# A change to a kernel

A Trainium2 kernel in raw Bass for eight cores. Each change is traced through the code before it is run; then its result is given, and at the end why.

## The reference

~~~python
import math
import jax, jax.numpy as jnp
from jax import lax
import numpy as np
D_MODEL = 1024
BATCH = 8
SEQ = 4096
DEPTH = 1
DEC_BATCH = 2
DEC_SEQ = 16384
PAST_LEN = 128
ATTN_WIDTH = D_MODEL // 2
CONV_WIDTH = D_MODEL - ATTN_WIDTH
HEAD_DIM = 64
N_ATTN_HEADS = ATTN_WIDTH // HEAD_DIM
ATTN_CONFIGS = ((128, 1), (512, 4), (2048, 16))
BLK = 64
CONV_K = 3
D_FF = ((int(math.ceil(8 * D_MODEL / 3)) + 255) // 256) * 256
IN_WIDTH = 3 * ATTN_WIDTH + 3 * CONV_WIDTH
ALPHA = (2.0 * DEPTH) ** 0.25
BETA = (8.0 * DEPTH) ** -0.25
LN_EPS = 1e-5
NEG = -1e30
kernel_name = "hymba_dilated_attn_shortconv_deepnorm_encoder"
def _alibi_slopes():
    return jnp.asarray(np.array([2.0 ** (-8.0 * (h + 1) / N_ATTN_HEADS) for h in range(N_ATTN_HEADS)], dtype=np.float32))
def _layernorm(x, g, b):
    xf = x.astype(jnp.float32)
    mu = jnp.mean(xf, axis=-1, keepdims=True)
    var = jnp.mean(jnp.square(xf - mu), axis=-1, keepdims=True)
    y = (xf - mu) * lax.rsqrt(var + LN_EPS) * g.astype(jnp.float32) + b.astype(jnp.float32)
    return y.astype(x.dtype)
def _rmsnorm(x, g):
    xf = x.astype(jnp.float32)
    y = xf * lax.rsqrt(jnp.mean(jnp.square(xf), axis=-1, keepdims=True) + LN_EPS) * g.astype(jnp.float32)
    return y.astype(x.dtype)
def _dilated_band_attention(q, k, v, window, dilation, slopes):
    B, S, H, Dh = q.shape
    d = dilation
    half = window // (2 * d)
    n = S // d
    nb = -(-n // BLK)
    n_pad = nb * BLK
    def to_sub(t):
        return t.reshape(B, n, d, H, Dh).transpose(0, 2, 1, 3, 4)
    qs = jnp.pad(to_sub(q), ((0, 0), (0, 0), (0, n_pad - n), (0, 0), (0, 0)))
    qs = qs.reshape(B, d, nb, BLK, H, Dh)
    pad_kv = ((0, 0), (0, 0), (BLK, n_pad - n + BLK), (0, 0), (0, 0))
    kp = jnp.pad(to_sub(k), pad_kv)
    vp = jnp.pad(to_sub(v), pad_kv)
    kb = jnp.concatenate([kp[:, :, o:o + n_pad].reshape(B, d, nb, BLK, H, Dh) for o in (0, BLK, 2 * BLK)], axis=3)
    vb = jnp.concatenate([vp[:, :, o:o + n_pad].reshape(B, d, nb, BLK, H, Dh) for o in (0, BLK, 2 * BLK)], axis=3)
    s = jnp.einsum('bdnqhc,bdnkhc->bdnhqk', qs, kb, preferred_element_type=jnp.float32) * (1.0 / math.sqrt(Dh))
    qi = jnp.arange(nb)[:, None] * BLK + jnp.arange(BLK)[None, :]
    kj = jnp.arange(nb)[:, None] * BLK - BLK + jnp.arange(3 * BLK)[None, :]
    rel = jnp.abs(qi[:, :, None] - kj[:, None, :])
    valid = ((kj >= 0) & (kj < n))[:, None, :] & (rel <= half)
    dist = (rel * d).astype(jnp.float32)
    bias = -slopes[None, :, None, None] * dist[:, None]
    s = jnp.where(valid[:, None], s + bias, NEG)
    m = jnp.max(s, axis=-1, keepdims=True)
    p = jnp.exp(s - m)
    den = jnp.sum(p, axis=-1, keepdims=True)
    lse = (m + jnp.log(den))[..., 0]
    o = jnp.einsum('bdnhqk,bdnkhc->bdnqhc', p / den, vb.astype(jnp.float32))
    o = o.reshape(B, d, n_pad, H, Dh)[:, :, :n].transpose(0, 2, 1, 3, 4).reshape(B, S, H, Dh)
    lse = lse.transpose(0, 1, 2, 4, 3).reshape(B, d, n_pad, H)[:, :, :n].transpose(0, 2, 1, 3).reshape(B, S, H)
    return o, lse
def _mixed_dilated_attention(q, k, v):
    slopes = _alibi_slopes()
    outs, lses = [], []
    for window, dilation in ATTN_CONFIGS:
        o, l = _dilated_band_attention(q, k, v, window, dilation, slopes)
        outs.append(o)
        lses.append(l)
    w = jax.nn.softmax(jnp.stack(lses, axis=-1), axis=-1)
    o = sum(outs[i] * w[..., i:i + 1] for i in range(len(ATTN_CONFIGS)))
    return o.astype(q.dtype)
def _short_conv(u, gate_b, gate_c, conv_w):
    h = gate_c * u
    hp = jnp.pad(h, ((0, 0), (1, 1), (0, 0)))
    c = conv_w[0] * hp[:, :-2] + conv_w[1] * hp[:, 1:-1] + conv_w[2] * hp[:, 2:]
    return gate_b * c
def _layer(x, w_in, conv_w, g_attn, g_conv, w_o, ln1_g, ln1_b, w_gate, w_up, w_down, ln2_g, ln2_b):
    B, S, _ = x.shape
    p = x @ w_in
    A = ATTN_WIDTH
    C = CONV_WIDTH
    q = p[..., 0:A].reshape(B, S, N_ATTN_HEADS, HEAD_DIM)
    k = p[..., A:2 * A].reshape(B, S, N_ATTN_HEADS, HEAD_DIM)
    v = p[..., 2 * A:3 * A].reshape(B, S, N_ATTN_HEADS, HEAD_DIM)
    u = p[..., 3 * A:3 * A + C]
    gate_b = p[..., 3 * A + C:3 * A + 2 * C]
    gate_c = p[..., 3 * A + 2 * C:3 * A + 3 * C]
    attn = _mixed_dilated_attention(q, k, v).reshape(B, S, A)
    conv = _short_conv(u, gate_b, gate_c, conv_w)
    mix = jnp.concatenate([_rmsnorm(attn, g_attn), _rmsnorm(conv, g_conv)], axis=-1) @ w_o
    x = _layernorm(ALPHA * x + mix, ln1_g, ln1_b)
    ffn = (jax.nn.silu(x @ w_gate) * (x @ w_up)) @ w_down
    x = _layernorm(ALPHA * x + ffn, ln2_g, ln2_b)
    return x
def setup_inputs(seed: int = 0) -> dict:
    key = jax.random.key(seed)
    ks = jax.random.split(key, 16)
    f32 = jnp.float32
    nrm = lambda k, s: jax.random.normal(k, s, dtype=f32)
    return {
        "x_prompt": nrm(ks[0], (BATCH, SEQ, D_MODEL)),
        "x_sample": nrm(ks[1], (DEC_BATCH, DEC_SEQ, D_MODEL)),
        "w_in": nrm(ks[2], (D_MODEL, IN_WIDTH)) * D_MODEL ** -0.5,
        "conv_w": nrm(ks[3], (CONV_K, CONV_WIDTH)) * CONV_K ** -0.5,
        "g_attn": 1.0 + 0.02 * nrm(ks[4], (ATTN_WIDTH,)),
        "g_conv": 1.0 + 0.02 * nrm(ks[5], (CONV_WIDTH,)),
        "w_o": nrm(ks[6], (D_MODEL, D_MODEL)) * (D_MODEL ** -0.5) * BETA,
        "ln1_g": 1.0 + 0.02 * nrm(ks[7], (D_MODEL,)),
        "ln1_b": 0.02 * nrm(ks[8], (D_MODEL,)),
        "w_gate": nrm(ks[9], (D_MODEL, D_FF)) * D_MODEL ** -0.5,
        "w_up": nrm(ks[10], (D_MODEL, D_FF)) * D_MODEL ** -0.5,
        "w_down": nrm(ks[11], (D_FF, D_MODEL)) * (D_FF ** -0.5) * BETA,
        "ln2_g": 1.0 + 0.02 * nrm(ks[12], (D_MODEL,)),
        "ln2_b": 0.02 * nrm(ks[13], (D_MODEL,)),
    }
def reference(x_prompt, x_sample, w_in, conv_w, g_attn, g_conv, w_o, ln1_g, ln1_b, w_gate, w_up, w_down, ln2_g, ln2_b):
    y_prompt = x_prompt
    y_sample = x_sample
    for _ in range(DEPTH):
        y_prompt = _layer(y_prompt, w_in, conv_w, g_attn, g_conv, w_o, ln1_g, ln1_b, w_gate, w_up, w_down, ln2_g, ln2_b)
        y_sample = _layer(y_sample, w_in, conv_w, g_attn, g_conv, w_o, ln1_g, ln1_b, w_gate, w_up, w_down, ln2_g, ln2_b)
    return (y_prompt, y_sample)
~~~

## The kernel

This version passes the check below. Parts that the changes do not touch are left out, as marked.

~~~python
import math
from contextlib import ExitStack
import numpy as np
import concourse.bass as bass
import concourse.mybir as mybir
from concourse.bass_utils import run_bass_kernel_spmd
F32 = mybir.dt.float32
BF16 = mybir.dt.bfloat16
ALU = mybir.AluOpType
AF = mybir.ActivationFunctionType
D = 1024
DFF = 2816
NF = DFF // 128
NOWN = 8192
WIN = 6144
HALO = 1024
ALPHA = 2.0 ** 0.25
LN_EPS = 1e-5
NEGB = -30000.0
NMB = 117
# ... lines 21 to 24 left out
        self.eng = eng
# ... lines 26 to 31 left out
class Prog:
    ENGS = ("tensor", "vector", "scalar", "gpsimd", "sync")
    def __init__(self, nc, es, dma_keys):
# ... lines 35 to 39 left out
        self.esem = {e: es.enter_context(nc.semaphore("pe_" + e)) for e in self.ENGS}
        self.dsem = {k: es.enter_context(nc.semaphore("dq_%d" % i)) for i, k in enumerate(dma_keys)}
# ... lines 42 to 47 left out
    def op(self, eng, fn, reads=(), writes=(), dma=None):
        o = _Op(eng, fn)
        deps = []
        for r in reads:
            w = self.last_w.get(r)
            if w is not None:
                deps.append(w)
        for wk in writes:
            w = self.last_w.get(wk)
            if w is not None:
                deps.append(w)
            deps.extend(self.readers.get(wk, ()))
        if self.barrier_deps[eng]:
            deps.extend(self.barrier_deps[eng])
            self.barrier_deps[eng] = []
        seen = set()
        for d in deps:
            if id(d) in seen:
                continue
            seen.add(id(d))
            if d.dma_key is None and d.eng == "tensor" and eng == "tensor" and dma is None:
                continue
            o.deps.append(d)
            d.signal = True
        if dma is not None:
            o.dma_key = dma
            self.dma_counts[dma] += 1
            o.dma_ord = self.dma_counts[dma]
            o.signal = True
            self.last_dma[dma] = o
        self.pending[eng].append(o)
        self.last_op[eng] = o
        for r in reads:
            self.readers.setdefault(r, []).append(o)
        for wk in writes:
            self.last_w[wk] = o
            self.readers[wk] = []
        self.nops += 1
        return o
    def flush(self, final=False):
# ... lines 88 to 102 left out
        def run(en, eng):
            waited = self.waited[en]
            for o in pend[en]:
                need = {}
                for d in o.deps:
                    if d.dma_key is not None:
                        key, val, sem = ("d", d.dma_key), 16 * d.dma_ord, dsem[d.dma_key]
                    else:
                        key, val, sem = ("e", d.eng), d.ordinal, esem[d.eng]
# ... lines 112 to 114 left out
                for key, (val, sem) in need.items():
# ... lines 116 to 118 left out
                    eng.wait_ge(sem, val)
# ... lines 120 to 122 left out
                elif o.signal:
                    inst.then_inc(esem[o.eng], 1)
            if final:
                for k, n in self.dma_counts.items():
                    if n and waited.get(("d", k), 0) < 16 * n and en in ("sync",):
                        eng.wait_ge(dsem[k], 16 * n)
# ... lines 129 to 148 left out
        for e in self.ENGS:
            self.barrier_deps[e] = list(bar)
def sl(start, n, step=1):
    return slice(start, start + (n - 1) * step + 1, step)
def build_nc(phases=("1a", "1b", "2"), dbg=False):
    SK = "ExternalOutput" if dbg else "Internal"
    nc = bass.Bass("TRN2", target_bir_lowering=False)
    dt = nc.dram_tensor
    xo = dt("xo", [NOWN, D], F32, kind="ExternalInput").ap()
    xh = dt("xh", [2 * HALO, D], F32, kind="ExternalInput").ap()
    mb_d = dt("mb", [128, 2 * NMB], F32, kind="ExternalInput").ap()
    etab_d = dt("etab", [128, 3 * 4 * 512], F32, kind="ExternalInput").ap()
    ident_d = dt("ident", [128, 128], F32, kind="ExternalInput").ap()
    w_in_d = dt("w_in", [D, 3 * D], F32, kind="ExternalInput").ap()
    w_o_d = dt("w_o", [D, D], F32, kind="ExternalInput").ap()
    w_gate_d = dt("w_gate", [D, DFF], F32, kind="ExternalInput").ap()
    w_up_d = dt("w_up", [D, DFF], F32, kind="ExternalInput").ap()
    w_down_d = dt("w_down", [DFF, D], F32, kind="ExternalInput").ap()
    cw_d = dt("cw", [128, 12], F32, kind="ExternalInput").ap()
    gcol_d = dt("gcol", [128, 8], F32, kind="ExternalInput").ap()
    lnp_d = dt("lnp", [128, 4 * D], F32, kind="ExternalInput").ap()
    lncol_d = dt("lncol", [128, 16], F32, kind="ExternalInput").ap()
    yo = dt("yo", [NOWN, D], F32, kind="ExternalOutput").ap()
    qs = dt("qs", [4, 128, NOWN], BF16, kind=SK).ap()
    ks = dt("ks", [4, 128, 2 * WIN], BF16, kind=SK).ap()
    vs = dt("vs", [4, 128, 2 * WIN], BF16, kind=SK).ap()
    ys = dt("ys", [4, 128, NOWN], BF16, kind=SK).ap()
# ... lines 176 to 186 stand in the diff
        identb = top.enter_context(nc.sbuf_tensor("identb", [128, 128], BF16))
        mbt = top.enter_context(nc.sbuf_tensor("mbt", [128, 2 * NMB], F32))
        cwt = top.enter_context(nc.sbuf_tensor("cwt", [128, 12], F32))
        gct = top.enter_context(nc.sbuf_tensor("gct", [128, 8], F32))
        lnc = top.enter_context(nc.sbuf_tensor("lnc", [128, 16], F32))
        def PS(b):
            return ("ps", b)
        P.op("sync", lambda e: e.dma_start(out=identf[:], in_=ident_d), writes=["identf"], dma="c_id")
        P.op("sync", lambda e: e.dma_start(out=mbt[:], in_=mb_d), writes=["mbt"], dma="c_mb")
        P.op("sync", lambda e: e.dma_start(out=cwt[:], in_=cw_d), writes=["cwt"], dma="c_cw")
        P.op("sync", lambda e: e.dma_start(out=gct[:], in_=gcol_d), writes=["gct"], dma="c_gc")
        P.op("sync", lambda e: e.dma_start(out=lnc[:], in_=lncol_d), writes=["lnc"], dma="c_lc")
        P.op("vector", lambda e: e.tensor_copy(out=identb[:], in_=identf[:]), reads=["identf"], writes=["identb"])
        with ExitStack() as s1:
          if "1a" in phases:
            sb = lambda name, shape, dtp: s1.enter_context(nc.sbuf_tensor("a_" + name, shape, dtp))
            ps = [s1.enter_context(nc.psum_tensor("psa%d" % i, [128, 512], F32)) for i in range(8)]
            win = sb("win", [128, 8, 3 * D], BF16)
            xt = [sb("xt%d" % i, [128, D], F32) for i in range(8)]
# ... lines 206 to 214 left out
            for cb in (1, 2, 0, 5, 3, 4):
                P.op("gpsimd", (lambda cb: lambda e: e.dma_start(out=win[:, :, cb * 512:(cb + 1) * 512], in_=w_in_d[:, cb * 512:(cb + 1) * 512].rearrange("(k p) n -> p k n", p=128)))(cb),
                     writes=[("win", cb), "win_ser"], dma="c_win")
            for f in range(NF if "nowgu" not in phases else 0):
                for g, wsrc in enumerate((w_gate_d, w_up_d)):
                    src = wsrc[:, f * 128:(f + 1) * 128].rearrange("(k p) n -> p k n", p=128)
                    dst = wgu[f, :, g * 1024:(g + 1) * 1024].rearrange("p (k n) -> p k n", k=8)
# ... lines 222 to 229 left out
            cnt = {"xt": 0, "st": 0, "tpb": 0, "pjb": 0, "gcs": 0, "yst": 0, "alt": 0}
# ... lines 231 to 236 left out
            def conv_finalize(c, n, slot_h, slot_g):
# ... lines 238 to 254 left out
                g0 = c * 4096 + (n - 2) * 512
# ... lines 256 to 272 left out
            def xload(ti):
                if ti >= len(all_tiles):
                    return
                c_, n_ = all_tiles[ti]
                src_, r0_ = tile_src(c_, n_)
                for tt in range(4):
                    xs = (ti * 4 + tt) % 8
# ... lines 280 to 284 left out
            for c in range(2 if "notiles" not in phases else 0):
# ... lines 286 to 293 left out
                for n in tiles:
                    own = 2 <= n <= 9
                    if own:
                        src, r0 = xo, c * 4096 + (n - 2) * 512
                    elif n < 2:
                        src, r0 = xh, n * 512
                    else:
                        src, r0 = xh, HALO + (n - 10) * 512
# ... lines 302 to 304 left out
                    for tt in range(4):
                        xs = (ti * 4 + tt) % 8
# ... lines 307 to 324 left out
                    for kind, j in groups:
# ... lines 326 to 334 left out
                        if kind == "q":
                            dst = qs[j, :, c * 4096 + (n - 2) * 512: c * 4096 + (n - 1) * 512]
                        elif kind == "k":
                            dst = ks[j, :, c * WIN + n * 512: c * WIN + (n + 1) * 512]
                        else:
                            dst = vs[j, :, c * WIN + n * 512: c * WIN + (n + 1) * 512]
                        P.op("sync", (lambda dst, ss: lambda e: e.dma_start(out=dst, in_=st[ss][:]))(dst, ss),
                             reads=[("st", ss)], dma="st%d" % ss)
                    if need_uc:
                        for j in range(4):
# ... lines 345 to 354 left out
                            bu = 2 + cnt["pjb"] % 6
                            cnt["pjb"] += 1
                            col0 = 1536 + j * 128
                            for k in range(8):
                                P.op("tensor", (lambda b, k, col0, xTs: lambda e: e.matmul(ps[b][:, :], lhsT=win[:, k, col0:col0 + 128], rhs=xT[xTs][:, k, :], start=(k == 0), stop=(k == 7)))(bu, k, col0, xTs),
                                     reads=[("win", col0 // 512)] + [("xT", xTs, t_, k // 4) for t_ in range(4)], writes=[PS(bu)])
                            P.op("vector", (lambda hs, j, b, gsl: lambda e: e.tensor_tensor(out=hb[hs][:, j, 1:513], in0=ps[b][:, :], in1=gcs[gsl][:], op=ALU.mult))(hs, j, bu, gsl),
                                 reads=[("gcs", gsl)], writes=[PS(bu), ("hb", hs, j)])
                            if own:
                                bg = 2 + cnt["pjb"] % 6
                                cnt["pjb"] += 1
                                col0 = 2048 + j * 128
                                for k in range(8):
                                    P.op("tensor", (lambda b, k, col0, xTs: lambda e: e.matmul(ps[b][:, :], lhsT=win[:, k, col0:col0 + 128], rhs=xT[xTs][:, k, :], start=(k == 0), stop=(k == 7)))(bg, k, col0, xTs),
                                         reads=[("win", col0 // 512)] + [("xT", xTs, t_, k // 4) for t_ in range(4)], writes=[PS(bg)])
                                P.op("scalar", (lambda gs, j, b: lambda e: e.activation(out=gbb[gs][:, j, :], in_=ps[b][:, :], func=AF.Copy))(gs, j, bg),
                                     writes=[PS(bg), ("gbb", gs, j)])
                        hkeys = [("hb", hs, j) for j in range(4)]
                        if prev_h is not None and prev_h[0] == n - 1:
# ... lines 374 to 376 left out
                            P.op("vector", (lambda hs, ph: lambda e: e.tensor_copy(out=hb[ph][:, :, 513:514], in_=hb[hs][:, :, 1:2]))(hs, ph),
                                 reads=hkeys, writes=[("hbg", ph)])
                            if 2 <= n - 1 <= 9:
                                conv_finalize(c, n - 1, ph, (n - 1) % 2)
                        else:
                            P.op("vector", (lambda hs: lambda e: e.memset(hb[hs][:, :, 0:1], 0.0))(hs), writes=[("hbg", hs)])
                        prev_h = (n, hs)
                        if c == 0 and n == 9:
# ... lines 385 to 390 stand in the diff
            ps = [None] * 8
            for i in (0, 1, 4, 5, 6, 7):
                ps[i] = s2.enter_context(nc.psum_tensor("psb%d" % i, [128, 512], F32))
            psb16 = {i: s2.enter_context(nc.psum_tensor("psh%d" % i, [128, 1024], BF16)) for i in (2, 3)}
            et = sb("et", [128, 3 * 4, 2, 256], BF16)
            Qp = [sb("Qp%d" % i, [128, 2, 4096], BF16) for i in range(2)]
            Kp = [sb("Kp%d" % i, [128, WIN], BF16) for i in range(2)]
# ... lines 398 to 403 left out
            P.op("gpsimd", lambda e: e.dma_start(out=et[:].rearrange("p a h n -> p (a h n)"), in_=etab_d), writes=["et"], dma="c_et")
# ... lines 405 to 409 left out
            bsmall = "bsmall" in phases
# ... lines 411 to 478 left out
            def back(u, U):
                vsl, psl = u % 8, u % 8
                c0, N, jj, ntile, d, Q, q0, di = U["c0"], U["N"], U["jj"], U["ntile"], U["d"], U["Q"], U["q0"], U["di"]
                for h2, pacc in ((0, U["pa"]), (1, U["pb"])):
                    P.op("tensor", (lambda pacc, h2, vsl, psl, c0, N, jj, ntile: lambda e: e.matmul(
                        ps[pacc][:, c0:c0 + N], lhsT=Va[vsl][:, h2 * 128:(h2 + 1) * 128], rhs=PT[psl][:, h2, 0:N],
                        start=(jj == 0), stop=(jj == ntile - 1), skip_group_check=True))(pacc, h2, vsl, psl, c0, N, jj, ntile),
                        reads=[("Va", vsl), ("VaO", vsl), ("PT", psl)], writes=[PS(pacc)])
                if U["last_of_blk"]:
                    for h2, pacc in ((0, U["pa"]), (1, U["pb"])):
                        if di == 0:
                            P.op("vector", (lambda h2, pacc, q0, Q, d: lambda e: e.tensor_copy(out=acc[h2][:, sl(q0, Q, d)], in_=ps[pacc][:, 0:Q]))(h2, pacc, q0, Q, d),
                                 writes=[PS(pacc), ("acc", h2)])
                        else:
                            P.op("vector", (lambda h2, pacc, q0, Q, d: lambda e: e.tensor_tensor(out=acc[h2][:, sl(q0, Q, d)], in0=ps[pacc][:, 0:Q], in1=acc[h2][:, sl(q0, Q, d)], op=ALU.add))(h2, pacc, q0, Q, d),
                                 writes=[PS(pacc), ("acc", h2)])
                if U["last_of_hp"]:
                    c, hp = U["c"], U["hp"]
                    asl = U["lp"]
                    for cc in range(4):
                        csl = slice(cc * 1024, (cc + 1) * 1024)
                        P.op("scalar", (lambda csl: lambda e: e.activation(out=rec[0:64, :], in_=acc[0][64:128, csl], func=AF.Ln))(csl), reads=[("acc", 0)], writes=["recA"])
                        P.op("scalar", lambda e: e.activation(out=rec[0:64, :], in_=rec[0:64, :], func=AF.Exp, scale=-1.0), writes=["recA"])
                        P.op("vector", (lambda asl, csl: lambda e: e.tensor_tensor(out=At[asl][0:64, csl], in0=acc[0][0:64, csl], in1=rec[0:64, :], op=ALU.mult))(asl, csl),
                             reads=[("acc", 0), "recA"], writes=[("At", asl)])
                        P.op("scalar", (lambda csl: lambda e: e.activation(out=rec[64:128, :], in_=acc[1][0:64, csl], func=AF.Ln))(csl), reads=[("acc", 1)], writes=["recB"])
                        P.op("scalar", lambda e: e.activation(out=rec[64:128, :], in_=rec[64:128, :], func=AF.Exp, scale=-1.0), writes=["recB"])
                        P.op("vector", (lambda asl, csl: lambda e: e.tensor_tensor(out=At[asl][64:128, csl], in0=acc[1][64:128, csl], in1=rec[64:128, :], op=ALU.mult))(asl, csl),
                             reads=[("acc", 1), "recB"], writes=[("At", asl)])
                    P.op("sync", (lambda asl, hp, c: lambda e: e.dma_start(out=ats[hp, :, c * 4096:(c + 1) * 4096], in_=At[asl][:]))(asl, hp, c),
                         reads=[("At", asl)], dma="at%d" % asl)
            SKEW = 4
            for i in range(len(units) + SKEW):
                if i < len(units):
                    front(i, units[i])
# ... lines 514 to 557 stand in the diff
            def tick():
                for it_ in deferred:
                    it_[0] -= 1
                due = [it_ for it_ in deferred if it_[0] <= 0]
# ... lines 562 to 729 stand in the diff
        P.flush(final=True)
    return nc
def _etab():
    slopes = np.array([2.0 ** (-8.0 * (h + 1) / 8) for h in range(8)], dtype=np.float64)
    a = np.arange(128)[:, None]
    b = np.arange(256)[None, :]
    band = ((b - a) >= 0) & ((b - a) <= 128)
# ... lines 737 to 743 left out
def _maskbias(valid):
    mb = np.zeros((128, 2 * NMB), dtype=np.float32)
    a = np.arange(128)
    for c in range(2):
        col = c * NMB
        for d, (k00, ntile) in zip(CFG, ((960, 33), (192, 9), (0, 3))):
            for r in range(d):
                for j in range(ntile):
                    w = (k00 + 128 * j + a) * d + r
                    mb[:, col] = np.where(valid[c][w], 0.0, NEGB)
                    col += 1
        assert col == (c + 1) * NMB
    return mb
_NC_CACHE = {}
def kernel(x_prompt, x_sample, w_in, conv_w, g_attn, g_conv, w_o, ln1_g, ln1_b, w_gate, w_up, w_down, ln2_g, ln2_b):
# ... lines 759 to 763 left out
    cw = f32(np.asarray(conv_w).reshape(3, 4, 128).transpose(2, 1, 0).reshape(128, 12))
    gcol = f32(np.concatenate([np.asarray(g_attn), np.asarray(g_conv)]).reshape(8, 128).T)
    lnp = f32(np.broadcast_to(np.stack([np.asarray(ln1_g), np.asarray(ln1_b), np.asarray(ln2_g), np.asarray(ln2_b)]).reshape(1, 4 * D), (128, 4 * D)))
# ... lines 767 to 770 left out
    for c in range(8):
        s, qd = c // 4, c % 4
        own0 = 4096 * qd
        xo = np.concatenate([x_prompt[c], x_sample[s, own0:own0 + 4096]], axis=0)
# ... lines 775 to 792 left out
    for c in range(8):
        yo = np.asarray(res.results[c]["yo"], dtype=np.float32)
# ... lines 795 to 798 left out
~~~

## The check

Each version is built for the chip and then run in the instruction-level simulator with its race detector on. The run must end, and the outputs must be finite and agree with the reference within bounds. A version can fail by a data race, a semaphore race, a deadlock, NaN or inf, wrong values, a read of memory that it has not written, or a refusal by the build. The simulator fills memory that was never written with NaN and refuses most reads of bytes that still belong to an earlier tile.

## Change 1, to the kernel above

~~~diff
--- before.py
+++ after.py
@@ -176,11 +176,11 @@
     ats = dt("ats", [4, 128, NOWN], BF16, kind=SK).ap()
     wgu = dt("wgu", [NF, 128, 2 * 8 * 128], BF16, kind=SK).ap()
     dma_keys = (["xt%d" % i for i in range(8)] + ["st%d" % i for i in range(12)] + ["yst0", "yst1", "zero"]
-                + ["c_%s" % n for n in ("mb", "et", "id", "cw", "gc", "ln", "win", "wo", "wo2", "wd", "lc")]
+                + ["c_%s" % n for n in ("mb", "et", "id", "cw", "gc", "ln", "win", "wo", "wo2", "lc")]
                 + ["wgu_c%d" % i for i in range(4)]
                 + ["ld_q0", "ld_q1", "ld_k0", "ld_k1", "ld_v0", "ld_v1", "at0", "at1"]
-                + ["a2_0", "a2_1", "y2_0", "y2_1", "x2_0", "x2_1", "x2_2", "x2_3", "wr0", "wr1", "wr2", "wr3",
-                   "o2_0", "o2_1"])
+                + ["a2_0", "y2_0", "x2_0", "x2_1", "x2_2", "wr0", "wr1", "wr2", "wr3",
+                   "o2_0", "o2_1"] + ["c_wd%d" % i for i in range(NF // 2)])
     with ExitStack() as top:
         P = Prog(nc, top, dma_keys)
         identf = top.enter_context(nc.sbuf_tensor("identf", [128, 128], F32))
@@ -385,6 +385,15 @@
                             P.op("vector", (lambda hs: lambda e: e.memset(hb[hs][:, :, 513:514], 0.0))(hs), writes=[("hbg", hs)])
                             conv_finalize(c, 9, hs, 9 % 2)
             P.flush()
+        wo = top.enter_context(nc.sbuf_tensor("c_wo", [128, 8, D], BF16))
+        wr = [top.enter_context(nc.sbuf_tensor("c_wr%d" % i, [128, 2, 8, 128], BF16)) for i in range(4)]
+        sw = ExitStack()
+        wos = [sw.enter_context(nc.sbuf_tensor("c_wos%d" % i, [128, D], F32)) for i in range(2)]
+        for j in range(8):
+            P.op("sync", (lambda j: lambda e: e.dma_start(out=wos[j % 2][:], in_=w_o_d[j * 128:(j + 1) * 128, :]))(j), writes=[("wos", j % 2)], dma="c_wo" if j % 2 == 0 else "c_wo2")
+            P.op("vector", (lambda j: lambda e: e.tensor_scalar(out=wo[:, j, :], in0=wos[j % 2][:], scalar1=gct[:, j:j + 1], scalar2=None, op0=ALU.mult))(j), reads=[("wos", j % 2), "gct"], writes=[("wo", j)])
+        for i in range(4):
+            P.op("sync", (lambda i: lambda e: e.dma_start(out=wr[i][:].rearrange("p g k n -> p (g k n)"), in_=wgu[i, :, :]))(i), writes=[("wr", i)], dma="wr%d" % i)
         with ExitStack() as s2:
           if "1b" in phases:
             sb = lambda name, shape, dtp: s2.enter_context(nc.sbuf_tensor("b_" + name, shape, dtp))
@@ -514,44 +523,46 @@
                 if i - SKEW >= 0:
                     back(i - SKEW, units[i - SKEW])
             P.flush()
+        sw.close()
         with ExitStack() as s3:
-          if "2" in phases:
             sb = lambda name, shape, dtp: s3.enter_context(nc.sbuf_tensor("c_" + name, shape, dtp))
-            ps = [s3.enter_context(nc.psum_tensor("psc%d" % i, [128, 512], F32)) for i in range(8)]
+            NPAIR = 4
+            pp = [s3.enter_context(nc.psum_tensor("psc%d" % i, [128, 2, 512], F32)) for i in range(NPAIR)]
             wd = sb("wd", [128, NF, D], BF16)
-            wo = sb("wo", [128, 8, D], BF16)
             lnp = sb("lnp", [128, 4, D], F32)
-            wr = [sb("wr%d" % i, [128, 2, 8, 128], BF16) for i in range(4)]
-            A2 = [sb("A2_%d" % i, [128, 4, 512], BF16) for i in range(2)]
-            Y2 = [sb("Y2_%d" % i, [128, 4, 512], BF16) for i in range(2)]
-            sq = sb("sq", [128, 8, 512], BF16)
+            A2 = sb("A2", [128, 4, 512], BF16)
+            Y2 = sb("Y2", [128, 4, 512], BF16)
+            sqA = sb("sqA", [128, 4, 512], BF16)
+            sqB = sb("sqB", [128, 4, 512], BF16)
             ones = sb("ones", [128, 2], BF16)
+            mhalf = sb("mhalf", [128, 8], F32)
             x2 = [sb("x2_%d" % i, [128, D], F32) for i in range(3)]
-            x1 = sb("x1", [128, 6, D], F32)
+            NX1 = 7
+            x1 = [sb("x1_%d" % i, [128, D], F32) for i in range(NX1)]
+            x1b = [sb("x1b%d" % i, [128, D], BF16) for i in range(3)]
             zb = sb("zb", [128, D], F32)
             zb2 = sb("zb2", [128, D], F32)
-            wof = zb2
             x1T = sb("x1T", [128, 8, 512], BF16)
             hT = sb("hT", [128, NF, 512], BF16)
             sg = [sb("sg%d" % i, [128, 512], F32) for i in range(2)]
             ob = [sb("ob%d" % i, [128, D], F32) for i in range(2)]
-            rs = sb("rs", [128, 8], F32)
+            rs = [sb("rs%d" % i, [128, 8], F32) for i in range(2)]
             stats = [sb("stats%d" % i, [128, 2, 6], F32) for i in range(2)]
             mv = [sb("mv%d" % i, [128, 2], F32) for i in range(2)]
-            sc = [sb("sc%d" % i, [128, 4], F32) for i in range(2)]
+            sc = [sb("sc%d" % i, [128, 2], F32) for i in range(2)]
+            EPS1 = LN_EPS / (ALPHA * ALPHA)
+            NB = NOWN // 512
+            cnt = {"pair": 0, "x2": 0, "ob": 0}
+            def next_pair():
+                i = cnt["pair"] % NPAIR
+                cnt["pair"] += 1
+                return i
+            def mm(out, lhsT, rhs, start, stop, reads, writes):
+                P.op("tensor", lambda e: e.matmul(out, lhsT=lhsT, rhs=rhs, start=start, stop=stop), reads=reads, writes=writes)
+            def load(dst, src, writes, dma, eng="sync"):
+                P.op(eng, lambda e: e.dma_start(out=dst, in_=src), writes=writes, dma=dma)
             P.op("vector", lambda e: e.memset(ones[:], 1.0), writes=["ones"])
-            def phase2_setup_rest():
-                for j in range(8):
-                    stg, skeys = (zb, [("zb", 0), ("zb", 1)]) if j % 2 == 0 else (zb2, [("zb2", 0), ("zb2", 1)])
-                    P.op("sync", (lambda j, stg: lambda e: e.dma_start(out=stg[:], in_=w_o_d[j * 128:(j + 1) * 128, :]))(j, stg), writes=skeys, dma="c_wo" if j % 2 == 0 else "c_wo2")
-                    P.op("vector", (lambda j, stg: lambda e: e.tensor_scalar(out=wo[:, j, :], in0=stg[:], scalar1=gct[:, j:j + 1], scalar2=None, op0=ALU.mult))(j, stg),
-                         reads=skeys + ["gct"], writes=[("wo", j)])
-                P.op("sync", lambda e: e.dma_start(out=lnp[:].rearrange("p a n -> p (a n)"), in_=lnp_d), writes=["lnp"], dma="c_ln")
-                for f0 in range(0, NF, 2):
-                    P.op("gpsimd", (lambda f0: lambda e: e.dma_start(out=wd[:, f0:f0 + 2, :], in_=w_down_d[f0 * 128:(f0 + 2) * 128, :].rearrange("(f p) n -> p f n", p=128)))(f0),
-                         writes=["wd"], dma="c_wd")
-            cnt = {"x2": 0, "wr": 0, "gb": 0, "db": 0, "ob": 0, "alt": 0}
-            EPS1 = LN_EPS / (ALPHA * ALPHA)
+            P.op("vector", lambda e: e.memset(mhalf[:], -0.5), writes=["mhalf"])
             deferred = []
             def defer(n, fn):
                 deferred.append([n, fn])
@@ -562,168 +573,151 @@
                 for it_ in due:
                     deferred.remove(it_)
                     it_[1]()
-            def layernorm(src, dst, gi, eps, src_keys, dst_key, gb_eng, si, apply_gb=True, pre=None, post=None, delay=0):
+            def ln_stats(src, src_keys, eps, si):
                 st_, mv_, sc_ = stats[si], mv[si], sc[si]
                 kk = lambda n: (n, si)
-                def stage_a():
-                    if pre is not None:
-                        pre()
-                    for hh in range(2):
-                        P.op("vector", (lambda hh: lambda e: e.bn_stats(out=st_[:, hh, :], in_=src[:, hh * 512:(hh + 1) * 512]))(hh),
-                             reads=src_keys, writes=[kk("stats%d" % hh)])
-                    P.op("vector", lambda e: e.bn_aggr(out=mv_[:], in_=st_[:].rearrange("p a s -> p (a s)")), reads=[kk("stats0"), kk("stats1")], writes=[kk("mv")])
-                    P.op("vector", lambda e: e.tensor_scalar(out=sc_[:, 0:1], in0=mv_[:, 1:2], scalar1=eps, scalar2=None, op0=ALU.add), reads=[kk("mv")], writes=[kk("sc0")])
-                def stage_b():
-                    P.op("scalar", lambda e: e.activation(out=sc_[:, 1:2], in_=sc_[:, 0:1], func=AF.Sqrt), reads=[kk("sc0")], writes=[kk("sc1")])
-                def stage_c():
-                    P.op("vector", lambda e: e.reciprocal(out=sc_[:, 2:3], in_=sc_[:, 1:2]), reads=[kk("sc1")], writes=[kk("sc2")])
-                    P.op("vector", lambda e: e.scalar_tensor_tensor(out=sc_[:, 3:4], in0=mv_[:, 0:1], scalar=-1.0, in1=sc_[:, 2:3], op0=ALU.mult, op1=ALU.mult), reads=[kk("mv"), kk("sc2")], writes=[kk("sc3")])
-                    P.op("vector", lambda e: e.tensor_scalar(out=dst, in0=src, scalar1=sc_[:, 2:3], scalar2=sc_[:, 3:4], op0=ALU.mult, op1=ALU.add), reads=[kk("sc2"), kk("sc3")] + list(src_keys), writes=[dst_key])
-                    if apply_gb:
-                        P.op(gb_eng, lambda e: e.tensor_tensor(out=dst, in0=dst, in1=lnp[:, gi, :], op=ALU.mult), reads=["lnp"], writes=[dst_key])
-                        P.op(gb_eng, lambda e: e.tensor_tensor(out=dst, in0=dst, in1=lnp[:, gi + 1, :], op=ALU.add), reads=["lnp"], writes=[dst_key])
-                    if post is not None:
-                        post()
-                if delay < 0:
-                    stage_a(); stage_b(); stage_c()
-                else:
-                    if delay == 0:
-                        stage_a()
-                    else:
-                        defer(delay, stage_a)
-                    defer(delay + 1, stage_b)
-                    defer(delay + 2, stage_c)
-            NB = NOWN // 512 if "p2small" not in phases else 2
+                for hh in range(2):
+                    P.op("vector", (lambda hh: lambda e: e.bn_stats(out=st_[:, hh, :], in_=src[:, hh * 512:(hh + 1) * 512]))(hh), reads=src_keys, writes=[kk("stats%d" % hh)])
+                P.op("vector", lambda e: e.bn_aggr(out=mv_[:], in_=st_[:].rearrange("p a s -> p (a s)")), reads=[kk("stats0"), kk("stats1")], writes=[kk("mv")])
+                P.op("vector", lambda e: e.tensor_scalar(out=sc_[:, 0:1], in0=mv_[:, 1:2], scalar1=eps, scalar2=None, op0=ALU.add), reads=[kk("mv")], writes=[kk("sc0")])
+                P.op("gpsimd", lambda e: e.tensor_tensor(out=sc_[:, 1:2], in0=sc_[:, 0:1], in1=mhalf[:, 0:1], op=ALU.pow), reads=[kk("sc0"), "mhalf"], writes=[kk("sc1")])
+            def ln_apply(dst, dst_key, src, src_keys, gi, si):
+                mv_, sc_ = mv[si], sc[si]
+                kk = lambda n: (n, si)
+                P.op("vector", lambda e: e.tensor_scalar(out=dst, in0=src, scalar1=mv_[:, 0:1], scalar2=sc_[:, 1:2], op0=ALU.subtract, op1=ALU.mult), reads=[kk("mv"), kk("sc1")] + src_keys, writes=[dst_key])
+                P.op("gpsimd", lambda e: e.tensor_tensor(out=dst, in0=dst, in1=lnp[:, gi, :], op=ALU.mult), reads=["lnp"], writes=[dst_key])
+                P.op("gpsimd", lambda e: e.tensor_tensor(out=dst, in0=dst, in1=lnp[:, gi + 1, :], op=ALU.add), reads=["lnp"], writes=[dst_key])
+            def front_load(tb):
+                g0 = tb * 512
+                for j in range(4):
+                    load(A2[:, j, :], ats[j, :, g0:g0 + 512], ["A2"], "a2_0")
+                    load(Y2[:, j, :], ys[j, :, g0:g0 + 512], ["Y2"], "y2_0")
+            def x2_load(tb, tt):
+                g, xs = tb * 512 + tt * 128, (tb * 4 + tt) % 3
+                load(x2[xs][:], xo[g:g + 128, :], [("x2", xs)], "x2_%d" % xs)
+            def front_sq(tb):
+                P.op("scalar", lambda e: e.activation(out=sqA[:], in_=A2[:], func=AF.Square), reads=["A2"], writes=["sqA"])
+                P.op("gpsimd", lambda e: e.tensor_tensor(out=sqB[:], in0=Y2[:], in1=Y2[:], op=ALU.mult), reads=["Y2"], writes=["sqB"])
+            def front_ssq(tb):
+                pi, ri = next_pair(), tb % 2
+                for tt in range(4):
+                    for ab, s_, k_ in ((0, sqA, "sqA"), (1, sqB, "sqB")):
+                        for j in range(4):
+                            mm(pp[pi][:, 0, tt * 2 + ab:tt * 2 + ab + 1], s_[:, j, tt * 128:(tt + 1) * 128], ones[:, 0:1], j == 0, j == 3, [k_, "ones"], [PS((pi, 0))])
+                P.op("vector", lambda e: e.tensor_scalar(out=rs[ri][:], in0=pp[pi][:, 0, 0:8], scalar1=ALPHA * ALPHA / 512.0, scalar2=LN_EPS * ALPHA * ALPHA, op0=ALU.mult, op1=ALU.add), writes=[PS((pi, 0)), ("rs", ri)])
+                P.op("gpsimd", lambda e: e.tensor_tensor(out=rs[ri][:], in0=rs[ri][:], in1=mhalf[:], op=ALU.pow), reads=["mhalf"], writes=[("rs", ri)])
+            def front_mix(tb, tt):
+                xs, xsl, ri = (tb * 4 + tt) % 3, (tb * 4 + tt) % NX1, tb % 2
+                for half in range(2):
+                    pi = next_pair()
+                    hsl = slice(half * 512, (half + 1) * 512)
+                    for ab, s_, k_ in ((0, A2, "A2"), (1, Y2, "Y2")):
+                        for j in range(4):
+                            mm(pp[pi][:, ab, :], s_[:, j, tt * 128:(tt + 1) * 128], wo[:, ab * 4 + j, hsl], j == 0, j == 3, [k_, ("wo", ab * 4 + j)], [PS((pi, ab))])
+                    P.op("vector", (lambda pi, hsl: lambda e: e.scalar_tensor_tensor(out=zb[:, hsl], in0=pp[pi][:, 0, :], scalar=rs[ri][:, 2 * tt:2 * tt + 1], in1=x2[xs][:, hsl], op0=ALU.mult, op1=ALU.add))(pi, hsl), reads=[("rs", ri), ("x2", xs)], writes=[PS((pi, 0)), ("zb", half)])
+                    P.op("vector", (lambda pi, hsl: lambda e: e.scalar_tensor_tensor(out=zb[:, hsl], in0=pp[pi][:, 1, :], scalar=rs[ri][:, 2 * tt + 1:2 * tt + 2], in1=zb[:, hsl], op0=ALU.mult, op1=ALU.add))(pi, hsl), reads=[("rs", ri)], writes=[PS((pi, 1)), ("zb", half)])
+                zk = [("zb", 0), ("zb", 1)]
+                ln_stats(zb, zk, EPS1, 0)
+                def apply():
+                    ln_apply(x1[xsl][:], ("x1", xsl), zb[:], zk, 0, 0)
+                def cast():
+                    xb = (tb * 4 + tt) % 3
+                    P.op("scalar", lambda e: e.activation(out=x1b[xb][:], in_=x1[xsl][:], func=AF.Copy), reads=[("x1", xsl)], writes=[("x1b", xb)])
+                return apply, cast
+            def front_tr(tb, tt):
+                xb, pi = (tb * 4 + tt) % 3, next_pair()
+                pv = pp[pi][:, 0, :].bitcast(BF16)
+                for k in range(8):
+                    P.op("tensor", (lambda k: lambda e: e.transpose(out=pv[:, k * 128:(k + 1) * 128], in_=x1b[xb][:, k * 128:(k + 1) * 128], identity=identb[:]))(k), reads=[("x1b", xb), "identb"], writes=[PS((pi, 0))])
+                P.op("scalar", lambda e: e.activation(out=x1T[:, :, tt * 128:(tt + 1) * 128], in_=pv.rearrange("p (k t) -> p k t", k=8), func=AF.Copy), writes=[PS((pi, 0)), ("x1T", tt)])
             x1T_keys = [("x1T", tt) for tt in range(4)]
-            def front_start(tb):
-                g0, bs = tb * 512, tb % 2
-                for j in range(4):
-                    P.op("sync", (lambda j, bs, g0: lambda e: e.dma_start(out=A2[bs][:, j, :], in_=ats[j, :, g0:g0 + 512]))(j, bs, g0), writes=[("A2", bs)], dma="a2_%d" % bs)
-                    P.op("sync", (lambda j, bs, g0: lambda e: e.dma_start(out=Y2[bs][:, j, :], in_=ys[j, :, g0:g0 + 512]))(j, bs, g0), writes=[("Y2", bs)], dma="y2_%d" % bs)
-                x2_load(tb, 0)
-                x2_load(tb, 1)
-            def front_sq(tb):
-                bs = tb % 2
-                P.op("scalar", (lambda bs: lambda e: e.activation(out=sq[:, 0:4, :], in_=A2[bs][:], func=AF.Square))(bs), reads=[("A2", bs)], writes=["sqA"])
-                P.op("gpsimd", (lambda bs: lambda e: e.tensor_tensor(out=sq[:, 4:8, :], in0=Y2[bs][:], in1=Y2[bs][:], op=ALU.mult))(bs), reads=[("Y2", bs)], writes=["sqB"])
-            def front_ssq(tb):
-                for tt in range(4):
-                    for ab in range(2):
-                        for j in range(4):
-                            P.op("tensor", (lambda tt, ab, j: lambda e: e.matmul(ps[3][:, tt * 2 + ab:tt * 2 + ab + 1], lhsT=sq[:, ab * 4 + j, tt * 128:(tt + 1) * 128], rhs=ones[:, 0:1], start=(j == 0), stop=(j == 3)))(tt, ab, j),
-                                 reads=["sqA" if ab == 0 else "sqB", "ones"], writes=[PS(3)])
-                P.op("vector", lambda e: e.tensor_scalar(out=rs[:], in0=ps[3][:, 0:8], scalar1=ALPHA * ALPHA / 512.0, scalar2=LN_EPS * ALPHA * ALPHA, op0=ALU.mult, op1=ALU.add), writes=[PS(3), "rs"])
-                P.op("scalar", lambda e: e.activation(out=rs[:], in_=rs[:], func=AF.Sqrt), writes=["rs"])
-                P.op("vector", lambda e: e.reciprocal(out=rs[:], in_=rs[:]), writes=["rs"])
-            def x2_load(tb, tt):
-                xs = (tb * 4 + tt) % 3
-                g = tb * 512 + tt * 128
-                P.op("sync", (lambda xs, g: lambda e: e.dma_start(out=x2[xs][:], in_=xo[g:g + 128, :]))(xs, g), writes=[("x2", xs)], dma="x2_%d" % xs)
-            def front_mix(tb, tt, immediate=False):
-                g0, bs = tb * 512, tb % 2
-                xs = (tb * 4 + tt) % 3
-                for ab, src2 in ((0, A2[bs]), (1, Y2[bs])):
-                    for half in range(2):
-                        b = ab * 2 + half
-                        for j in range(4):
-                            P.op("tensor", (lambda b, src2, j, tt, ab, half: lambda e: e.matmul(ps[b][:, :], lhsT=src2[:, j, tt * 128:(tt + 1) * 128], rhs=wo[:, ab * 4 + j, half * 512:(half + 1) * 512], start=(j == 0), stop=(j == 3)))(b, src2, j, tt, ab, half),
-                                 reads=[("A2", bs) if ab == 0 else ("Y2", bs), ("wo", ab * 4 + j)], writes=[PS(b)])
-                def stt():
-                    for half in range(2):
-                        hsl = slice(half * 512, (half + 1) * 512)
-                        P.op("vector", (lambda half, hsl, xs, tt: lambda e: e.scalar_tensor_tensor(out=zb[:, hsl], in0=ps[half][:, :], scalar=rs[:, 2 * tt:2 * tt + 1], in1=x2[xs][:, hsl], op0=ALU.mult, op1=ALU.add))(half, hsl, xs, tt),
-                             reads=["rs", ("x2", xs)], writes=[PS(half), ("zb", half)])
-                        P.op("vector", (lambda half, hsl, tt: lambda e: e.scalar_tensor_tensor(out=zb[:, hsl], in0=ps[2 + half][:, :], scalar=rs[:, 2 * tt + 1:2 * tt + 2], in1=zb[:, hsl], op0=ALU.mult, op1=ALU.add))(half, hsl, tt),
-                             reads=["rs"], writes=[PS(2 + half), ("zb", half)])
-                    if tt + 2 < 4:
-                        x2_load(tb, tt + 2)
-                xsl = (tb * 4 + tt) % 6
-                layernorm(zb[:], x1[:, xsl, :], 0, EPS1, [("zb", 0), ("zb", 1)], ("x1", xsl), "gpsimd", 0, apply_gb=False, pre=stt, delay=(-1 if immediate else 1))
-            def front_tr(tb, tt):
-                xsl = (tb * 4 + tt) % 6
-                for kg in range(2):
-                    b = 6 + kg
-                    for kk in range(4):
-                        k = kg * 4 + kk
-                        P.op("tensor", (lambda b, kk, k, xsl: lambda e: e.transpose(out=ps[b][:, kk * 128:(kk + 1) * 128], in_=x1[:, xsl, k * 128:(k + 1) * 128], identity=identf[:]))(b, kk, k, xsl),
-                             reads=[("x1", xsl), "identf"], writes=[PS(b)])
-                    for kk in range(4):
-                        k = kg * 4 + kk
-                        cnt["alt"] += 1
-                        if cnt["alt"] % 2:
-                            P.op("scalar", (lambda b, kk, k, tt: lambda e: e.activation(out=x1T[:, k, tt * 128:(tt + 1) * 128], in_=ps[b][:, kk * 128:(kk + 1) * 128], func=AF.Identity, bias=lnc[:, 8 + k:9 + k], scale=lnc[:, k:k + 1]))(b, kk, k, tt),
-                                 reads=["lnc"], writes=[PS(b), ("x1T", tt)])
-                        else:
-                            P.op("vector", (lambda b, kk, k, tt: lambda e: e.tensor_scalar(out=x1T[:, k, tt * 128:(tt + 1) * 128], in0=ps[b][:, kk * 128:(kk + 1) * 128], scalar1=lnc[:, k:k + 1], scalar2=lnc[:, 8 + k:9 + k], op0=ALU.mult, op1=ALU.add))(b, kk, k, tt),
-                                 reads=["lnc"], writes=[PS(b), ("x1T", tt)])
-                P.op("gpsimd", (lambda xsl: lambda e: e.tensor_tensor(out=x1[:, xsl, :], in0=x1[:, xsl, :], in1=lnp[:, 0, :], op=ALU.mult))(xsl), reads=["lnp"], writes=[("x1", xsl)])
-                P.op("gpsimd", (lambda xsl: lambda e: e.tensor_tensor(out=x1[:, xsl, :], in0=x1[:, xsl, :], in1=lnp[:, 1, :], op=ALU.add))(xsl), reads=["lnp"], writes=[("x1", xsl)])
             def wload(gidx):
-                if gidx >= NB * NF:
-                    return
-                ws, f = gidx % 4, gidx % NF
-                P.op("sync", (lambda ws, f: lambda e: e.dma_start(out=wr[ws][:].rearrange("p g k n -> p (g k n)"), in_=wgu[f, :, :]))(ws, f), writes=[("wr", ws)], dma="wr%d" % ws)
-            def gateup(tb, hooks=()):
-                for f in range(NF):
-                    for hf, hfn in hooks:
-                        if hf == f:
-                            hfn()
-                    gidx = tb * NF + f
-                    ws = gidx % 4
-                    gbk = 4 + 2 * (gidx % 2)
-                    for g in range(2):
-                        for k in range(8):
-                            P.op("tensor", (lambda gbk, g, k, ws: lambda e: e.matmul(ps[gbk + g][:, :], lhsT=wr[ws][:, g, k, :], rhs=x1T[:, k, :], start=(k == 0), stop=(k == 7)))(gbk, g, k, ws),
-                                 reads=[("wr", ws)] + x1T_keys, writes=[PS(gbk + g)])
-                    wload(gidx + 4)
-                    sgs = f % 2
-                    P.op("scalar", (lambda sgs, gbk: lambda e: e.activation(out=sg[sgs][:], in_=ps[gbk][:, :], func=AF.Silu))(sgs, gbk), writes=[PS(gbk), ("sg", sgs)])
-                    P.op("vector", (lambda sgs, gbk, f: lambda e: e.tensor_tensor(out=hT[:, f, :], in0=ps[gbk + 1][:, :], in1=sg[sgs][:], op=ALU.mult))(sgs, gbk, f),
-                         reads=[("sg", sgs)], writes=[PS(gbk + 1), ("hT", f)])
-                    tick()
+                if gidx < NB * NF:
+                    ws, f = gidx % 4, gidx % NF
+                    load(wr[ws][:].rearrange("p g k n -> p (g k n)"), wgu[f, :, :], [("wr", ws)], "wr%d" % ws)
+            def gateup(tb, f):
+                gidx = tb * NF + f
+                ws, pi, sgs = gidx % 4, next_pair(), f % 2
+                for g in range(2):
+                    for k in range(8):
+                        mm(pp[pi][:, g, :], wr[ws][:, g, k, :], x1T[:, k, :], k == 0, k == 7, [("wr", ws)] + x1T_keys, [PS((pi, g))])
+                wload(gidx + 4)
+                P.op("scalar", lambda e: e.activation(out=sg[sgs][:], in_=pp[pi][:, 0, :], func=AF.Silu), writes=[PS((pi, 0)), ("sg", sgs)])
+                P.op("vector", lambda e: e.tensor_tensor(out=hT[:, f, :], in0=pp[pi][:, 1, :], in1=sg[sgs][:], op=ALU.mult), reads=[("sg", sgs)], writes=[PS((pi, 1)), ("hT", f)])
             def down(tb, tt):
-                g0 = tb * 512
+                pi, xsl = next_pair(), (tb * 4 + tt) % NX1
+                g, os_ = tb * 512 + tt * 128, cnt["ob"] % 2
+                cnt["ob"] += 1
+                zk = [("zb2", 0), ("zb2", 1)]
                 for half in range(2):
-                    b = 4 + half
-                    xsl = (tb * 4 + tt) % 6
                     hsl = slice(half * 512, (half + 1) * 512)
                     for f in range(NF):
-                        P.op("tensor", (lambda b, f, tt, half: lambda e: e.matmul(ps[b][:, :], lhsT=hT[:, f, tt * 128:(tt + 1) * 128], rhs=wd[:, f, half * 512:(half + 1) * 512], start=(f == 0), stop=(f == NF - 1)))(b, f, tt, half),
-                             reads=[("hT", f), "wd"], writes=[PS(b)])
-                        if f == 10 or f == NF - 1:
+                        mm(pp[pi][:, half, :], hT[:, f, tt * 128:(tt + 1) * 128], wd[:, f, hsl], f == 0, f == NF - 1, [("hT", f), ("wd", f // 2)], [PS((pi, half))])
+                        if f == 10:
                             tick()
-                    P.op("vector", (lambda b, hsl, xsl: lambda e: e.scalar_tensor_tensor(out=zb2[:, hsl], in0=x1[:, xsl, hsl], scalar=ALPHA, in1=ps[b][:, :], op0=ALU.mult, op1=ALU.add))(b, hsl, xsl),
-                         reads=[("x1", xsl)], writes=[PS(b), ("zb2", half)])
-            def down_ln(tb, tt):
-                g = tb * 512 + tt * 128
-                os_ = cnt["ob"] % 2
-                cnt["ob"] += 1
+                    P.op("vector", (lambda half, hsl: lambda e: e.scalar_tensor_tensor(out=zb2[:, hsl], in0=x1[xsl][:, hsl], scalar=ALPHA, in1=pp[pi][:, half, :], op0=ALU.mult, op1=ALU.add))(half, hsl), reads=[("x1", xsl)], writes=[PS((pi, half)), ("zb2", half)])
+                    if half == 0:
+                        tick()
+                ln_stats(zb2, zk, LN_EPS, 1)
                 def store():
-                    P.op("sync", (lambda os_, g: lambda e: e.dma_start(out=yo[g:g + 128, :], in_=ob[os_][:]))(os_, g), reads=[("ob", os_)], dma="o2_%d" % os_)
-                layernorm(zb2[:], ob[os_][:], 2, LN_EPS, [("zb2", 0), ("zb2", 1)], ("ob", os_), "gpsimd", 1, post=store, delay=0)
-            front_start(0)
-            for g in range(4):
-                wload(g)
-            phase2_setup_rest()
+                    P.op("sync", lambda e: e.dma_start(out=yo[g:g + 128, :], in_=ob[os_][:]), reads=[("ob", os_)], dma="o2_%d" % os_)
+                defer(2, lambda: ln_apply(ob[os_][:], ("ob", os_), zb2[:], zk, 2, 1))
+                defer(5, store)
+                tick()
+            def mix_deferred(tb, tt):
+                apply, cast = front_mix(tb, tt)
+                defer(2, apply)
+                defer(5, cast)
+            load(lnp[:].rearrange("p a n -> p (a n)"), lnp_d, ["lnp"], "c_ln")
+            front_load(0)
+            x2_load(0, 0)
+            x2_load(0, 1)
+            x2_load(0, 2)
+            for f0 in range(0, NF, 2):
+                load(wd[:, f0:f0 + 2, :], w_down_d[f0 * 128:(f0 + 2) * 128, :].rearrange("(f p) n -> p f n", p=128), [("wd", f0 // 2)], "c_wd%d" % (f0 // 2), eng="gpsimd")
             front_sq(0)
             front_ssq(0)
             for tt in range(4):
-                front_mix(0, tt, immediate=True)
-                front_tr(0, tt)
+                apply, cast = front_mix(0, tt)
+                apply()
+                cast()
+                if tt == 0:
+                    x2_load(0, 3)
+                if tt > 0:
+                    front_tr(0, tt - 1)
+            front_tr(0, 3)
             for tb in range(NB):
                 nxt = tb + 1 < NB
-                if nxt:
-                    gateup(tb, hooks=((1, (lambda tb: lambda: front_start(tb + 1))(tb)), (6, (lambda tb: lambda: front_sq(tb + 1))(tb)), (9, (lambda tb: lambda: front_ssq(tb + 1))(tb)),
-                                      (13, (lambda tb: lambda: front_mix(tb + 1, 0))(tb)), (18, (lambda tb: lambda: front_mix(tb + 1, 1))(tb))))
-                else:
-                    gateup(tb)
+                for f in range(NF):
+                    if nxt:
+                        if f == 1:
+                            front_load(tb + 1)
+                            x2_load(tb + 1, 0)
+                            x2_load(tb + 1, 1)
+                            x2_load(tb + 1, 2)
+                        if f == 4:
+                            front_sq(tb + 1)
+                        if f == 6:
+                            front_ssq(tb + 1)
+                        if f in (9, 13):
+                            mix_deferred(tb + 1, (f - 9) // 4)
+                        if f == 13:
+                            x2_load(tb + 1, 3)
+                        if f == 17:
+                            mix_deferred(tb + 1, 2)
+                    gateup(tb, f)
+                    tick()
                 for tt in range(4):
                     down(tb, tt)
                     if nxt:
-                        if tt < 2:
-                            front_mix(tb + 1, tt + 2)
-                        front_tr(tb + 1, tt)
-                    down_ln(tb, tt)
+                        if tt == 0:
+                            front_tr(tb + 1, 0)
+                            front_tr(tb + 1, 1)
+                            mix_deferred(tb + 1, 3)
+                        if tt == 1:
+                            front_tr(tb + 1, 2)
+                        if tt == 3:
+                            front_tr(tb + 1, 3)
             while deferred:
                 tick()
             P.flush()
~~~

### Trace

1. Hunks in order.
 - `dma_keys` drops `c_wd`, `a2_1`, `y2_1`, `x2_3` and adds `c_wd0..10`.
 - After the 1a flush, `wo`, `wr[0..3]` and two `wos` buffers are allocated. `wo` is filled by DMA plus VectorE, and `wr` from `wgu[0..3]`.
 - After 1b comes `sw.close()`; the `if "2"` guard goes.
 - Phase 2 PSUM becomes four pairs [128,2,512]. A2 and Y2 become single, x1 gets 7 slots, `x1b` gets 3, `rs` gets 2, and `mhalf` is new.
 - Sqrt plus reciprocal becomes `ALU.pow` on GpSimd. Layernorm is split into stats and apply; transposes go through bf16 with a bitcast PSUM view.
 - Gate/up, down, deferral counts and the driver loops are rewritten.

2. Semaphores. 8+12+3=23 keys, +10 `c_`=33, +4=37, +8=45, +11=56, +11=67, and 5 engine semaphores make 72, below the 256 on the core, of which some are reserved. The printed new code uses a2_0, y2_0, x2_0..2, wr0..3, o2_0..1 and c_wd0..10 (`f0 // 2` reaches 10), all declared.

3. SBUF in phase 2, bytes per partition.
 - wd 45056, lnp 16384, A2+Y2 8192, sqA+sqB 8192, ones+mhalf 36, x2 12288, x1 28672, x1b 6144, zb+zb2 8192, x1T 8192, hT 22528, sg 4096, ob 8192, rs 64, stats 96, mv 16, sc 16. Sum 176356.
 - Add wo 16384 and wr 16384: 209124. Top level is 512+256+936+48+32+64=1848, giving 210972.
 - The Trainium skill's SBUF page gives 224-16, about 208 KiB, which is about 212,800. About 1,800 bytes remain, and rounding the small tensors to 32 bytes costs under 300. It fits narrowly.

4. SBUF in 1b grows by 16384+16384+8192=40960. Printed there are et 12288, Qp 32768 and Kp 24576; the rest is left out, so the total cannot be formed. Buffers named in `back` (acc, At, rec, Va, PT) suggest room, but that is not proof. Allocation nesting is LIFO: wo and wr on top, then sw, then s2 closes, then `sw.close()`.

5. Could the early loads overwrite live 1a memory or read `wgu` too soon? They follow `P.flush()`, whose end sets `self.barrier_deps[e] = list(bar)`, and the first sync and vector ops take those deps. The building of `bar` is left out; `last_dma` and `last_op` are kept by `op`. Inside the fill, the j=2 DMA writes ("wos",0), so it waits on the j=0 tensor_scalar, which waited on its own DMA. No cycle forms. After 1b the barrier again precedes reuse of the `wos` bytes.

6. `wr` use: gidx 0..3 find blocks 0..3 loaded; `wload(4)` after gateup 0 writes slot 0 with f=4, ordered behind the readers. At gidx 22, slot 2 holds f=0, loaded by `wload(22)` after gidx 18. It matches.

7. PSUM: each pair is 4096 bytes, two banks; four pairs fill 8. A [:,g,:] view is exactly one bank. ssq puts eight one-column groups in one bank, one after another. A later start clears bits, not data, and no finished group is resumed, so values stay. mix groups per `ab` are in separate banks. Deferred functions call neither `next_pair` nor PSUM, so a tick inside `down` cannot steal its pair.

8. Is `zb` overwritten before the deferred apply? `tick` decrements, then runs entries at 0.
 - Mix 0 at f=9: apply at the end of f=10, cast at the end of f=13.
 - Mix 1 at the start of f=13: apply end f=14, cast end f=17.
 - Mix 2 at f=17: apply end f=18, cast end f=21.
 - Mix 3 after down 0: down 1 ticks at half 0 f=10, after half 0, half 1 f=10, and the end. Apply comes at the second, cast at down 2's first.
 Each apply precedes the next mix, so zb, mv and sc of index 0 are intact.

9. Same question for `zb2`. down 0 defers apply by 2; its own last tick makes 1, and down 1's f=10 tick in half 0 runs it. The overwrite of `zb2` is issued after that loop. The store (5) runs at down 1's last tick; `ob[0]` is rewritten at down 3's first tick. For down 3 of a block, apply falls at f=0 and store at f=3 of the next. The tail `while deferred` drains the end.

10. Transposes: front_tr 0 and 1 come after down 0 (casts at f=13, f=17), 2 after down 1 (f=21), 3 after down 3 (cast in down 2). All casts precede. `x1b` slot of tile 3 equals that of tile 0, already transposed. x1T is rewritten only after all 22 gateups of the block.

11. x1 with 7 slots: for tb=0 tiles 0..3 are live while 4,5,6 are written at f=10,14,18. Tile 7 takes slot 0, applied in down 1, after down 0 used it. x2: tile 7 shares slot 1 with tile 4, loaded at f=13 after mix at f=9. A2 reloads at f=1; its last reader, mix 3, was issued in the preceding block's down 0. The four loads of A2 share a key but chain by last_w, so the shared semaphore is never met by two in flight.

12. Arithmetic. rs = (a²·ssq/512 + a²·eps)^-0.5 = 1/(a·rms), then plus x, with EPS1=eps/a²: the scaled layernorm. Apply is (x-mean)·rstd by subtract, mult. Gamma and beta are now applied before the cast, so dropping the `lnc` scale at transpose is consistent, and the residual uses the same x1.

13. Operands. GpSimd pow touches SBUF only; `mhalf` is memset by VectorE and read under "mhalf". The Trainium skill does not say whether pow is allowed there. Each scalar_tensor_tensor has one PSUM tensor. The bf16 transpose has a bf16 output: [128,512] F32 bitcast gives 1024 elements, one bank, unit step, blocks of 128, aligned pairs. ScalarE only reads it. Closures bind hh, k, half, hsl, pi, and j and i in the early fills, where loops move; other names are per-call locals.

14. Same-engine order: `op` skips deps only tensor to tensor, so the in-place GpSimd chains and VectorE bn chain wait through semaphores. Row sections all start at partition 0.

15. Weighing: no failure was found. The remaining exposure is build-side: about 1,800 spare bytes, the unseen 1b total, pow on GpSimd and the bitcast. The riskiest new access is the deferred read of `zb`, closed by `defer(2, apply)` against mixes at f 9, 13, 17. The forecast is a pass.

Verdict before the run: it passes the check (chance of passing: 83 in 100).

### Result

The version passed the check. It also gave the right result on a Trainium2 chip.

## Why change 1 passed

A near version gave wrong values:

~~~text
output 0 (8, 4096, 1024): relative error 1.885e-01 (under 2e-2 is asked for); farthest at (4, 3178, 910): 2.2005257606506348 for -0.0004944801330566406
output 1 (2, 16384, 1024): relative error 2.017e-01 (under 2e-2 is asked for); farthest at (1, 3079, 583): 2.1912777423858643 for -0.065511055290699
~~~

From that version to this one:

~~~diff
--- before.py
+++ after.py
@@ -540,5 +540,5 @@
             NX1 = 7
             x1 = [sb("x1_%d" % i, [128, D], F32) for i in range(NX1)]
-            x1b = [sb("x1b%d" % i, [128, D], BF16) for i in range(2)]
+            x1b = [sb("x1b%d" % i, [128, D], BF16) for i in range(3)]
             zb = sb("zb", [128, D], F32)
             zb2 = sb("zb2", [128, D], F32)
@@ -622,9 +622,9 @@
                     ln_apply(x1[xsl][:], ("x1", xsl), zb[:], zk, 0, 0)
                 def cast():
-                    xb = (tb * 4 + tt) % 2
+                    xb = (tb * 4 + tt) % 3
                     P.op("scalar", lambda e: e.activation(out=x1b[xb][:], in_=x1[xsl][:], func=AF.Copy), reads=[("x1", xsl)], writes=[("x1b", xb)])
                 return apply, cast
             def front_tr(tb, tt):
-                xb, pi = (tb * 4 + tt) % 2, next_pair()
+                xb, pi = (tb * 4 + tt) % 3, next_pair()
                 pv = pp[pi][:, 0, :].bitcast(BF16)
                 for k in range(8):
~~~

The place that could most easily have broken is the bf16 staging of `x1b` between a deferred `cast` and its `front_tr`. In a steady block the casts of tiles 0, 1 and 2 of the next block run at the ends of f=13, 17 and 21, but `front_tr(tb + 1, 0)` is issued only after `down(tb, 0)`. Three tiles are therefore live at once. `xb = (tb * 4 + tt) % 3` gives them three slots. Tile 3 takes tile 0's slot, but its cast falls in `down` 2, after that transpose.

With `% 2`, tile 2's cast overwrote tile 0's slot before the transpose. Every access was still ordered through the `("x1b", xb)` key, so there was no race; tile 0 simply got tile 2's activations in gate/up. The message fits. Token 3178 is 106 into its 512-token block and 3079 is 7 into its block, both within tile 0 (offsets 0 to 127). About a quarter of the tokens would be wrong, block 0 excepted, because its prologue transposes each tile one step behind. That share is derived from the code; the message gives only the farthest points. The rule, that program order fixes which value a reused slot holds, comes from the code (`last_w`, `readers`).

The trace in hindsight. The forecast was right. Step 10 decided it: it set the cast times of step 8 against the transposes and the slot shared by tiles 0 and 3. Step 15, however, named the deferred read of `zb` as the riskiest access, while the near version broke at `x1b`. Steps 4 and 5 rested on left-out lines: the 1b allocations and the building of `bar`. The pass settles those, the about 1,800 spare bytes, `ALU.pow` on GpSimd and the bitcast transpose output, for the checker; the correct chip run supports them there too.

To carry over. When work is deferred by ticks and its consumer is issued elsewhere, list when each tile's slot is written and when it is last read, and count the tiles live at once against the modulus; key-based ordering keeps a too-small ring race-free but not correct.
